# A change to a kernel

A Trainium2 kernel in raw Bass. Each change is traced through the code before it is run; then its result is given, and at the end why.

## The inputs

From the reference program:

~~~python
D_MODEL = 1024
BATCH = 1
SEQ = 512
DEPTH = 1
CTX_LEN = 256
GRID_W = 64
N_MIXERS = 2
EPS = 1e-6
N_MOD = 6
HG_EXPAND = 128
HG_HEADS = D_MODEL // HG_EXPAND
HG_DV = D_MODEL // HG_HEADS
HG_CHUNK = 64
N_HG_PROJ = 5
POOL_WINDOWS = (2, 4, 8, 16)
POOL_GROUPS = len(POOL_WINDOWS)
POOL_GDIM = D_MODEL // POOL_GROUPS
N_EXPERTS = 16
N_EXPERT_GROUPS = 4
EXPERTS_PER_GROUP = N_EXPERTS // N_EXPERT_GROUPS
TOP_K = 2
D_EXPERT = 256
DEPTH_2 = 2
CHUNK = 64
N_CONV_LAYERS = (DEPTH_2 + 1) // 2
N_GDN_LAYERS = DEPTH_2 // 2
CONV_WIDTH = 3
GDN_HEADS = 8
GDN_HEAD_DIM = D_MODEL // GDN_HEADS
GDN_QK_DIM = GDN_HEADS * GDN_HEAD_DIM
GDN_V_DIM = GDN_HEADS * GDN_HEAD_DIM
GDN_CONV_WIDTH = 4
GDN_IN_DIM = 2 * GDN_QK_DIM + 2 * GDN_V_DIM + 2 * GDN_HEADS
N_GROUPS = 8
EXPERTS_PER_GROUP_2 = 8
N_EXPERTS_2 = N_GROUPS * EXPERTS_PER_GROUP_2
D_EXPERT_2 = D_MODEL // 4
D_SHARED = D_MODEL // 2
MOE_BLOCK = 128
NORM_EPS = 1e-6
_drawn_inputs = setup_inputs
def setup_inputs(seed=0):
    out = dict(first_inputs(seed))
    for name, value in second_inputs(seed + 1).items():
        if name != "x":
            out[name + "_2"] = value
    return out
def setup_inputs(seed=0):
    import zlib
    import numpy as np
    out = dict(_drawn_inputs(seed))
    spreads = {}
    factors = {'ctx': 27.267,
     'c_ctx': 6.793,
     'hg_lb_bwd': 2.975,
     'gdn_norm_w_2': 14.11,
     'moe_group_b_2': 5.052,
     'moe_expert_b_2': 5.57,
     'hg_lb_fwd': 4.157}
    for name, (base, spread) in spreads.items():
        noise = np.random.default_rng([zlib.crc32(name.encode()), seed]).standard_normal(out[name].shape)
        drawn = base * np.exp(spread * noise) if base else spread * noise
        out[name] = __import__('jax').numpy.asarray(drawn.astype(out[name].dtype))
    for name, factor in factors.items():
        out[name] = (out[name] * factor).astype(out[name].dtype)
    return out
~~~

## The kernel

This version passes the check below. Parts that the changes do not touch are left out, as marked.

~~~python
F = 1024
NTOK = 512
NCTX = 256
EPS = 1e-6
class Dry:
    def __getattr__(self, name):
        return lambda *a, **k: self
    def __enter__(self):
        return self
    def __exit__(self, *a):
        return False
    def __gt__(self, other):
        return self
class Line:
    def __init__(self, name, sem, marks):
        self.name, self.sem, self.marks = name, sem, marks
    def begin(self, e):
        self.e, self.n, self.passed = e, 0, {}
    def mark(self, *label):
        self.n += 1
        if label:
            self.marks[label] = (self.sem, self.n)
        return self.sem, 1
    def here(self):
        return (self.sem, self.n)
    def end(self, name):
        self.marks["end", name, self.name] = self.here()
    def wait_ge(self, *marks):
        for m in marks:
            if m is not None and m[1] > self.passed.get(m[0], 0):
                self.e.wait_ge(m[0], m[1])
                self.passed[m[0]] = m[1]
    def skip(self, before):
        if before:
            self.e.wait_ge(self.sem, before)
        if self.n > before:
            self.e.sem_inc(self.sem, self.n - before)
class Arrive:
    def __init__(self, sem, marks):
        self.sem, self.marks, self.n = sem, marks, 0
    def next(self, *label):
        self.n += 1
        if label:
            self.marks[label] = (self.sem, 16 * self.n)
        return self.sem, 16
    def skip(self, e, before):
        if before:
            e.wait_ge(self.sem, 16 * before)
        if self.n > before:
            e.sem_inc(self.sem, 16 * (self.n - before))
class Turn:
    def __init__(self, which, held):
        self.which, self.held, self.n = list(which), held, 0
    def take(self, done):
        i = self.which[self.n % len(self.which)]
        self.n += 1
        before, self.held[i] = self.held.get(i), done
        return i, before
def program(nc, I, out):
# ... lines 60 to 71 left out
    def sb(name, shape, dt=f32):
        return ctx.enter_context(nc.sbuf_tensor(name, shape, dt))
    def sem(name):
        return ctx.enter_context(nc.semaphore(name))
    RINGN = 8
    second = {}
    AR0 = RINGN * 2048
    for at_, n in ((2048, 2 * 2048), (6 * 2048 + 1024, 1024), (AR0 + 30976, 1024), (2 * 2048, 2 * 2048), (4 * 2048, 4 * 2048), (AR0 + 23040, 2048), (AR0 + 29184, 512), *((AR0 + o, 4096) for o in (6144, 8192, 12288, 16384, 18432, 20480, 27136)),
                   *((AR0 + o, 6144) for o in (0, 17408, 23552))):
        with nc.sbuf_tensor(f"before{at_}", [128, at_], f32):
            with nc.sbuf_tensor(f"second{at_}", [128, n], f32r) as second[at_]:
                pass
    ring = sb("ring", [128, RINGN * 2048])
    ar = sb("arena", [128, 32256])
    ident, ones, triS, b64 = (sb(n, [128, 128]) for n in ("ident", "ones", "triS", "b64"))
    trib, onesb = (sb(n, [128, 128], bf16) for n in ("trib", "onesb"))
    mf = sb("mf", [128, 128])
    mfi, mbi = sb("mfi", [128, 128], i32), sb("mbi", [128, 128], i32)
    mbc, mbsc, idc = (sb(n, [128, 64]) for n in ("mbc", "mbsc", "idc"))
    levc = [sb(f"lev{n}", [128, 64]) for n in (8, 16, 32, 64)]
    smask = sb("smask", [128, 768])
    iota = sb("iota", [128, 128])
    thr = sb("thr", [128, 24])
    epsc = sb("epsc", [128, 2])
    tok1 = sb("tok1", [128, 4])
    tile128 = sb("tile128", [128, 4])
    wrt = sb("wrt", [128, 584])
    cols = sb("cols", [128, 512])
    sc = sb("sc", [128, 24])
    mod1 = sb("mod1", [128, 96])
    mod2 = sb("mod2", [128, 96])
    nrm = sb("nrm", [128, 64])
# ... lines 104 to 110 stand in the diff
        for s in shape:
            n *= s
        v = ar[:, off:off + n]
        if len(shape) == 1:
            return v
        names = "abcd"[:len(shape)]
        return v.rearrange(f"p ({' '.join(names)}) -> p {' '.join(names)}", **dict(zip(names, shape)))
    def part(off):
        return second[AR0 + off][:, :].rearrange("p (k n) -> p k n", k=8)
    def bc(a, *shape):
        return a.to_broadcast([a.shape[0], *shape])
    marks, bank_of, slot_of, pair_of = {}, {}, {}, {}
    state = {}
# ... lines 124 to 130 stand in the diff
    d_comb = [sem(f"d_comb{i}") for i in range(8)]
    d_over = [[sem(f"d_over{j}_{i}") for i in range(n)] for j, n in enumerate((8, 8, 8))]
    def at(*label):
        m = marks.get(label)
        if m is None and not state["dry"]:
            raise KeyError(label)
        return m
    def fresh(dry):
        state.clear()
        state["dry"] = dry
        state["slots"], state["banks"], state["pairs"] = {}, {}, {}
        state["ring"] = {i: Arrive(s, marks) for i, s in enumerate(d_ring + d_more)}
        state["d"] = {n: Arrive(s, marks) for n, s in d_sem.items()}
        state["comb"] = [Arrive(s, marks) for s in d_comb]
        state["over"] = [[Arrive(s, marks) for s in row] for row in d_over]
    def D(name):
        return state["d"][name]
    def banks(*which):
        return Turn(which, state["banks"])
    def slots(*which):
        return Turn(which, state["slots"])
# ... lines 152 to 155 left out
    def take(turn, *label, done=None):
        bank_of[label], before = turn.take(done or ("ev", *label))
        if before:
            P.wait_ge(at(*before))
# ... lines 160 to 166 left out
    def tr(o, i):
        return P.e.transpose(o, i, ident[:, :])
# ... lines 169 to 188 left out
    def cp(o, a, *label):
        V.wait_ge(V.here())
        V.e.tensor_copy(o, a).then_inc(*V.mark(*label))
    def recip(o, a, *label):
        V.wait_ge(V.here())
        V.e.reciprocal(o, a).then_inc(*V.mark(*label))
    def gtt(o, a, b, op, *label):
        G.wait_ge(G.here())
        G.e.tensor_tensor(o, a, b, op).then_inc(*G.mark(*label))
    def gcp(o, a, *label):
        G.wait_ge(G.here())
        G.e.tensor_copy(o, a).then_inc(*G.mark(*label))
    def fill(o, v, *label):
        G.wait_ge(G.here())
        G.e.memset(o, v).then_inc(*G.mark(*label))
    def sel(o, i, pattern, base, cm, *label, op=ALU.is_ge, fillv=0.0):
# ... lines 205 to 211 stand in the diff
        a = ring[:, s * 2048:s * 2048 + n] if s < RINGN else spare[:, 0:n] if s == SPARE else view(EXTRA[s], n)
        return a.rearrange("p (k n) -> p k n", k=k)
    def load(turn, src, k, done, *label, n=2048):
        slot_of[label], before = turn.take(done)
        if before:
            S.wait_ge(at(*before))
        S.e.dma_start(unit(*label, k=k, n=n), src).then_inc(*state["ring"][slot_of[label]].next("ld", *label))
    def cols_of(w, c0):
        return w[:, c0:c0 + 256].rearrange("(k p) n -> p k n", p=128)
    def load2(turn, src, *label):
        load(turn, src, 8, ("lo", *label), *label)
    def pair(*label):
        i = pair_of.get(label, 0)
        return [second[4 * 2048][:, (2 * i + j) * 2048:(2 * i + j + 1) * 2048].rearrange("p (k n) -> p k n", k=8) for j in range(2)]
    def high(done, *label):
        pair_of[label], before = state["pairs"]["turn"].take(done)
        A.wait_ge(at("ld", *label), at(*before) if before else None)
        act(pair(*label)[0], unit(*label), ACT.Copy, "hi", *label)
    def low(*label):
        hi, lo = pair(*label)
# ... lines 232 to 234 left out
        hi, lo = pair(*label)
# ... lines 236 to 243 left out
    xl = view(20480, 4, F)
    xc = view(24576, 2, F)
# ... lines 246 to 275 left out
    y_ds = {ne: nc.dram_tensor(f"y_d{ne}", ((ne + nov) * c_, F), f32, kind="Internal").ap()
            for ne, c_, nov in ((16, 64, 16),)}
    xn_d = nc.dram_tensor("xn_d", (NTOK, F), f32, kind="Internal").ap()
    x_d = nc.dram_tensor("x_d", (NTOK, F), f32, kind="Internal").ap()
# ... lines 280 to 313 left out
        G.e.iota(ioti, pattern=[[1, 128]], base=0, channel_multiplier=0).then_inc(*G.mark())
# ... lines 315 to 330 left out
        which = MODS[n // 24][1]
# ... lines 332 to 338 left out
    def mod_turn_pe(g, turn):
        b = take(turn, "modt", g)
        P.wait_ge(at("ev", "mod", g))
        for f in range(2):
            i = tr(b[:, f * 128:(f + 1) * 128], mrows[g % 2][:, f * 128:(f + 1) * 128])
# ... lines 344 to 358 left out
    def first_sp():
        S.e.dma_start(xc, I["ctx"][0].rearrange("(t p) d -> p t d", p=128)).then_inc(*D("xc").next("ld", "xc"))
        S.e.dma_start(xl, I["x"][0].rearrange("(t p) d -> p t d", p=128)).then_inc(*D("xl").next("ld", "xl"))
        S.wait_ge(at("stage0"))
        for j, r, src in STAGED:
            S.e.dma_start(stage[r:r + src.shape[0], j, :], src).then_inc(*D("stage").next("ld", "stage"))
        turn = slots(*range(8))
        for n in range(8):
            mod_sp(n, turn)
        S.wait_ge(at("ld", "mod", 6))
        load2(slots(1), cols_of(w_in, F), "v", 0)
        S.wait_ge(at("ld", "mod", 7))
        turn = slots(2, 3, 17, 18)
        for n in range(8, 12):
            mod_sp(n, turn)
        load2(slots(0), cols_of(w_in, F + 256), "v", 1)
        for o, src in ROWS:
            S.e.dma_start(o, src.partition_broadcast(128)).then_inc(*D("rows").next("ld", "rows"))
    def first_pe():
        turn = state["all"] = banks(0, 1, 2, 4, 5, 6, 7)
        b = take(turn, "cols")
        P.wait_ge(at("ident"), at("ld", "stage"))
        for j in range(4):
            i = tr(b[:, j * 128:(j + 1) * 128], stage[:, j, :])
        i.then_inc(*P.mark("ps", "cols"))
        def turned_x(k):
            b, b2 = take(turn, "hc", k), take(turn, "hl", k)
            P.wait_ge(at("xn"))
            for t in range(2):
                tr(b[:, t * 128:(t + 1) * 128], xc[:, t, k * 128:(k + 1) * 128])
            for t in range(4):
                i = tr(b2[:, t * 128:(t + 1) * 128], xl[:, t, k * 128:(k + 1) * 128])
# ... lines 391 to 423 left out
    def first_ac():
# ... lines 425 to 429 left out
        for t in range(6):
            act(view(19456, F), xc[:, t, :] if t < 2 else xl[:, t - 2, :], ACT.Square, accum_out=rs[:, t:t + 1])
        rsqrt(rs[:, 0:6], F, "rs")
# ... lines 433 to 441 left out
    v = view(6144, 6, F)
    sg = view(12288, 4, F)
    og = view(16384, 4, F)
# ... lines 445 to 448 left out
    zrow = view(16384, F)
    def value_sp():
        turn = slots(1, 0)
        for u in range(2, 4):
            load2(turn, cols_of(w_in, F + 256 * u), "v", u)
    def value_pe():
        turn = state["all"]
# ... lines 456 to 534 left out
    def value_gp():
# ... lines 536 to 538 left out
        for ne, c_, p in ((16, 64, 128),):
            o = y_ds[ne][ne * c_:, :]
            G.e.dma_start(o.rearrange("(t p) d -> p t d", p=p), bc(zrow[0:p].unsqueeze(1), o.shape[0] // p, F)).then_inc(*D("zero").next("zero"))
# ... lines 542 to 560 left out
    hraw = {key: ring[:, o:o + 1024].rearrange("p (k n) -> p k n", k=8)
# ... lines 562 to 567 left out
    def half_sp(key, h, done):
        c0 = {"q": 0, 0: 2 * F, 1: 3 * F}[key] + 128 * h
        S.wait_ge(at(*done))
        S.e.dma_start(hraw[key], w_in[:, c0:c0 + 128].rearrange("(k p) n -> p k n", p=128)).then_inc(*D(f"z{key}" if key != "q" else "zq").next("ld", "h", key, h))
# ... lines 572 to 576 left out
    def hgrn_sp():
# ... lines 578 to 581 left out
        turn = slots(0, 4)
# ... lines 583 to 585 left out
        for it in range(16):
            if it == 14:
                state["slots"].update({s_: ("ps", "z", 15) for s_ in (1, 2, 3)})
                load2(slots(1), cols_of(w_in, 4 * F), "g", 0)
# ... lines 590 to 596 left out
        hi, lo = h2p[7]
# ... lines 598 to 613 left out
        hi, lo = h2p[5]
# ... lines 615 to 620 left out
    def scores_pe(it):
        d, i_ = it % 2, it % 2
        turn = state["body"]
        ba, bb = take(turn, "kda", it), take(turn, "kdb", it)
        P.wait_ge(at("ve", it))
        for t in range(6):
            i = tr((ba if t < 4 else bb)[:, (t % 4) * 128:(t % 4) * 128 + 128], kd[i_][:, t * 128:(t + 1) * 128])
# ... lines 628 to 783 left out
        hi, lo = h2p[slot]
# ... lines 785 to 833 left out
    def states_ve(it):
# ... lines 835 to 838 left out
        before = None
        for s0 in (0, 4):
# ... lines 841 to 843 left out
            for x_, t in enumerate(some):
# ... lines 845 to 850 left out
                else:
                    stt(dst, before, dec[i][:, t:t + 1], kv, ALU.mult, ALU.add, *label)
                before = dst
# ... lines 854 to 902 left out
    def transposed2_pe(src, name, turn, stage):
        bs = [take(turn, name, k) for k in range(8)]
        for t in range(4):
            P.wait_ge(at("xn", stage, t))
            for k in range(8):
                i = tr(bs[k][:, t * 128:(t + 1) * 128], src[:, t, k * 128:(k + 1) * 128])
# ... lines 909 to 929 left out
    def row_gp(col, diag, name, *before):
        G.wait_ge(*before)
# ... lines 932 to 943 left out
        hi, lo = pair(name, u)
# ... lines 945 to 974 left out
    ab_d = nc.dram_tensor("ab_d", (3, 2, F), f32, kind="Internal").ap()
    abm = [small[:, 128:144], small[:, 144:160], small[:, 224:240]]
    oT = part(6144), part(20480)
    x = view(0, 4, F)
    grow = view(27136, F)
    tmpo = view(11264, 2, 2, 256)
    W_OUT = I["hg_w_out"][0]
    def gate_sp():
        turn = slots(0, 1)
        for u in range(3):
            load2(turn, cols_of(w_in, 4 * F + 256 * u + 256), "g", u + 1)
        load2(turn, cols_of(W_OUT, 0), "wo", 0)
        S.wait_ge(at("ps", "g", 3, 1))
        S.e.dma_start(x, I["x"][0].rearrange("(t p) d -> p t d", p=128)).then_inc(*D("x").next("ld", "x"))
        turn = slots(2, 3, 0)
# ... lines 990 to 993 left out
    def turn_gated_pe(u, turn):
        P.wait_ge(at("gated", u))
        for k in (2 * u, 2 * u + 1):
            b = take(turn, "oT", k)
            for t in range(4):
                i = tr(b[:, t * 128:(t + 1) * 128], og[:, t, k * 128:(k + 1) * 128])
            i.then_inc(*P.mark("ps", "oT", k))
    def gate_pe():
        turn = state["all"]
        gated_half_pe(hg2, "g", 0, 1, turn, latent)
        for u in range(1, 4):
            gated_pe(hg2, "g", u, turn, latent)
            if u == 2:
                row_pe(view(10240, F), "g1row", turn)
# ... lines 1008 to 1013 left out
        prep_pe(MO[0])
# ... lines 1015 to 1019 left out
    def gate_ve():
# ... lines 1021 to 1048 left out
        for u in range(2):
# ... lines 1050 to 1056 left out
            prep_ve(MO[0], u)
# ... lines 1058 to 1077 left out
                high(("ps", "wo", 0, 1), "wo", 0)
        turn_gated_ac(2)
        turn_gated_ac(3)
        tables()
        for u in range(3):
            high(("ps", "wo", u + 1, 1), "wo", u + 1)
    def gate_gp():
        G.end("hgrn")
        meet(G, "hgrn")
        row_gp(m1[:, 16:24, 0], view(10240, F), "g1row", at("gts"))
        G.wait_ge(G.here())
        for i, a in enumerate((ABS1[:, 32:48], abn[0][1], abn[1][1])):
            G.e.dma_start(ab_d[i].rearrange("s (k p) -> p s k", p=128), a.rearrange("p (s k) -> p s k", k=8),
                          allow_slow_non_contiguous=True).then_inc(*D("ab_d").next("ab_d"))
        G.wait_ge(at("ab_d"))
        for i, a in enumerate(abm):
            G.e.dma_start(a.rearrange("p (s k) -> p s k", k=8), ab_d[i].rearrange("s (p k) -> p s k", p=128),
# ... lines 1095 to 1101 stand in the diff
    AT = [view(22528 + 256 * i, 2, 128) for i in range(2)]
    YB = [view(23040 + 1024 * i, F) for i in range(2)]
    YP = [second[AR0 + 23040][:, 1024 * i:1024 * i + 1024] for i in range(2)]
    WT = second[AR0 + 29184][:, :]
    GROW, DIAG = view(25088, F), view(26112, F)
    SHA = view(27136, 4, 512)
    RTX = view(29768, 2048)
    RTY = view(31816, 64)
    FROW = view(27136, F)
    YG = [view(16384 + 1024 * t, F) for t in range(4)]
    def square(src, c, *label):
        act(DIAG, src, ACT.Square, accum_out=rs[:, c:c + 1])
        rsqrt(rs[:, c:c + 1], F, *label)
    def norm_x(name, t):
        A.wait_ge(at("sq2", name, t))
        act(XN[:, t, :], x[:, t, :], ACT.Copy, "xn", name, t, scale=rs[:, 4 + t:5 + t])
    def norm_mixed_ve(name, t):
        V.wait_ge(at("sq2", name, t))
        ts(XN[:, t, :].rearrange("q (k p) -> q k p", k=8), x[:, t, :].rearrange("q (p k) -> q k p", k=8), rs[:, 4 + t:5 + t], None, ALU.mult, None, "xn", name, t)
    def norm_x_ve(name, t):
        V.wait_ge(at("sq2", name, t))
# ... lines 1123 to 1129 left out
    def tiles_ac(name, first, after):
        for i in range(6):
            if i < 4:
                first(i)
            if 1 <= i <= 4:
                after(i - 1)
            if i >= 2:
                norm_x(name, i - 2)
    def again_ac(name, t):
        A.wait_ge(at("x", name, t))
        square(x[:, t, :], 4 + t, "sq2", name, t)
    def norm1_ac():
        for t in range(4):
            A.wait_ge(at("x1", t))
            square(x[:, t, :], 4 + t, "sq2", "h", t)
            if t == 3:
                h2T_ac(MO[0], 0)
        for t in range(1, 4):
            h2T_ac(MO[0], t)
    def norm1_ve():
        for t in range(4):
# ... lines 1151 to 1156 left out
            if t == 3:
                h2T_ve(MO[0], 0)
        h2T_ve(MO[0], 1)
        norm_mixed_ve("h", 3)
        for t in (2, 3):
            h2T_ve(MO[0], t)
# ... lines 1163 to 1189 left out
    def add_rows_ac(proj, name, m):
        for t in range(4):
# ... lines 1192 to 1196 left out
            rsqrt(rs[:, t:t + 1], F, "sq", name, t)
# ... lines 1198 to 1200 left out
    class Moe:
        def __init__(self, i, before, NE, ab_, weights, shared, gate_col, router):
            self.i, self.before, self.NE, self.ab, self.weights, self.shared = i, before, NE, ab_, weights, shared
            self.gate_col, self.router = gate_col, router
            self.G_, self.C, self.NTH, self.NOV = (2, 64, 7, 16) if i == 0 else (4, 32, 15, 32)
            self.W = self.C
            self.NS, self.NV = NE // self.G_, self.NOV // self.G_
            self.NB = self.NS + self.NV
            self.NP = self.NS + (0 if i else 4)
            self.y_d, self.NY = y_ds.get(NE), (NE + self.NOV) * self.C
# ... lines 1211 to 1214 left out
            self.hs2 = [slice(self.W * h, self.W * h + self.W) for h in range(self.G_)]
            tmp, NB, NOV = self.tmp, self.NB, self.NOV
            self.R = self.G_ * self.C
# ... lines 1218 to 1230 left out
            self.pp, self.ee, self.oo, self.bb, self.ff, self.hh, self.rr, self.uu = (tmp(4, 2) for _ in range(8))
# ... lines 1232 to 1235 left out
            self.tz, self.idx = tmp(NB), tmp(NB).bitcast(i32)
            self.ei, self.eii, self.nvi = tmp(NOV), tmp(NOV).bitcast(i32), tmp(1).bitcast(i32)
            self.ybuf = [view(o + 1024 * j, F) for o, k in ((16384, 4), (14336, 2), (29768, 2)) for j in range(k)]
# ... lines 1239 to 1241 left out
            self.after = ("ps", {"h": "wo", "c": "co", "g": "go"}[before], 3, 1)
# ... lines 1243 to 1250 left out
    MO = [Moe(0, "h", 16, abm[0], (I["moe_w_gate"][0], I["moe_w_up"][0], I["moe_w_down"][0]), None, m1[:, 40:48, 0], [I["router_w"]])]
    for i in range(2):
        MO.append(Moe(i + 1, "cg"[i], 64, abm[i + 1], (I["moe_w_gate_2"][i], I["moe_w_up_2"][i], I["moe_w_down_2"][i]),
# ... lines 1254 to 1267 left out
    def overflow(m, line, count, body, *arrivals):
        def rest(j):
            body(m.NS + j)
            if j + 1 < m.NV:
                maybe(line, count > m.G_ * (j + 1), lambda: rest(j + 1), *arrivals)
        j0 = m.NP - m.NS
        maybe(line, count > m.G_ * j0, lambda: rest(j0), *arrivals)
    def router_sp(m):
        if m.i:
            S.wait_ge(at("ps", "L", m.i - 1))
        c = 0
        for src in m.router:
            n = src.shape[1]
            S.e.dma_start(m.wr[:, :, c:c + n], src.rearrange("(p k) n -> p k n", p=128), allow_slow_non_contiguous=True).then_inc(*D(f"router{m.i}").next("router", m.i))
            c += n
    def moe_load(m, turn, n, ws, hs_=None):
        if n >= m.NS:
            extra_load(m, turn, n, ws)
            return
        for w in ws:
            for h in hs_ or range(m.G_):
                load(turn, m.weights[w][m.G_ * n + h].rearrange("(p k) n -> p k n", p=128), (8, 8, 2)[w], done_with(m, n, w), "m", m.i, n, w, h)
    def extra_load(m, turn, n, ws):
        S.wait_ge(at("ei", m.i))
        for w in ws:
            for h in range(m.G_):
                src, j = None, m.G_ * (n - m.NS) + h
                if not state["dry"]:
                    e = S.e.value_load(m.eii[0:1, j:j + 1], min_val=0, max_val=m.NE - 1)
# ... lines 1297 to 1300 left out
    def moe_load_more(m, turn, n, count):
        apart = {(0, 0): 8, (0, 1): 11, (1, 0): 13} if m.shared and n == m.NS else {}
        if apart:
            state["slots"][13] = ("ps", "sd", m.i, 3, 1)
        for w in range(3):
            for h in range(m.G_):
                j = m.G_ * (n - m.NS) + h
                wt, k = m.weights[w], (8, 8, 2)[w]
                mine = slots(apart[w, h]) if (w, h) in apart else turn
                arrive = state["ring"][mine.which[mine.n % len(mine.which)]]
                def fetch():
                    src = None
                    if not state["dry"]:
                        e = S.e.value_load(m.eii[0:1, j:j + 1], min_val=0, max_val=m.NE - 1)
                        src = wt[bass.ds(e, 1)].rearrange("a (p k) n -> p (a k) n", p=128)
                    load(mine, src, k, done_with(m, n, w), "m", m.i, n, w, h)
                if h:
                    maybe(S, count > j, fetch, arrive)
                else:
                    fetch()
    SIDE = (1, 2, 1, 2, 2, 1, 2, 1, 0, 2, 2, 2, 2)
    def side_steps(n):
        return SIDE[n] if n < len(SIDE) else 0
    def piece_sp(m, q):
        p, w, h = q // 4, q // 2 % 2, q % 2
        src = m.shared[w][:, 256 * p:256 * p + 256].rearrange("(p h k) n -> p h k n", h=2, k=4)[:, h]
        load(slots(15 + h), src, 4, ("ps", "sh", m.i, p, w, h), "sh", m.i, p, w, h, n=1024)
    def shared_down_sp(m, j):
        load(slots((11, 8)[j]), m.shared[2][256 * j:256 * j + 256, :].rearrange("(k p) n -> p k n", p=128), 2, ("ps", "sd", m.i, 3, 1), "sd", m.i, j)
    def expert_sp(m, turn, n, w, h):
# ... lines 1331 to 1337 stand in the diff
            expert_sp(m, turn, 0, w, h)
        for q in range(2):
            piece_sp(m, q)
        for n, w, h in ((0, 1, 2), (0, 1, 3), (1, 0, 0), (1, 0, 1)):
            expert_sp(m, turn, n, w, h)
        S.wait_ge(at("xn_d", m.i), at("ps", "h2T", m.i, 3, 1))
        expert_sp(m, slots(9), 1, 0, 2)
        expert_sp(m, slots(10), 1, 0, 3)
        expert_sp(m, slots(14), 1, 1, 0)
        for q in range(2, 4):
            piece_sp(m, q)
        for h in range(1, 4):
            expert_sp(m, turn, 1, 1, h)
    def moe_sp(m, turn):
# ... lines 1352 to 1357 stand in the diff
            S.wait_ge(at("xn_d", m.i), at("ps", "h2T", m.i, 3, 1))
            moe_load(m, slots(9, 10), 0, (2,))
            moe_load(m, slots(17, 18), 2, (0,))
            moe_load(m, slots(8), 2, (1,), (0,))
            moe_load(m, turn, 2, (1,), (1,))
        for n in range(m.NP):
            if m.shared and 2 <= n <= 5:
                piece_sp(m, n + 2)
            if m.shared and n in (6, 8):
                if n == 6:
                    state["slots"][11] = ("tokf2", m.i)
                else:
                    state["slots"][8] = ("ps", "sh", m.i, 1, 1, 1)
                shared_down_sp(m, n // 8)
            if n > 1 or n and m.shared:
                moe_load(m, turn, n - 1, (2,))
            if (0 if m.shared else 1) < n < m.NP - 1:
                moe_load(m, turn, n + 1, (0, 1))
        count = count_of(m, S)
# ... lines 1377 to 1383 stand in the diff
                S.e.dma_start(out[0, t * 128:(t + 1) * 128, :], x[:, t, :]).then_inc(*D("out").next("out"))
        elif m.shared:
            S.wait_ge(at("ps", "cm", m.i, m.NB - 1, 3, 1))
        else:
            S.wait_ge(at("comb", m.i, 7))
    def turn_pe(m, n):
        turn = state["units"]
# ... lines 1391 to 1397 stand in the diff
        b2 = take(turn, "gu", m.i, n, 0), take(turn, "gu", m.i, n, 1)
        P.wait_ge(at("ev", "ta", m.i, n), at("ev", "tb", m.i, n))
        for w, b in enumerate(b2):
            P.wait_ge(*(at("ld", "m", m.i, n, w, h) for h in range(m.G_)))
            us = [unit("m", m.i, n, w, h) for h in range(m.G_)]
            for k in range(8):
                for h in range(m.G_):
                    i = mm(b[m.hs2[h], 0:256], XGT[n % 2][:, k, m.C * h:m.C * h + m.W], us[h][:, k, :], k == 0, k == 7)
            i.then_inc(*P.mark("ps", "gu", m.i, n, w))
            if between and w == 0:
                next(between, None)
    def hidden_pe(m, n):
        b = take(state["units"], "hid", m.i, n)
        P.wait_ge(at("ev", "gu", m.i, n, 1))
        for f in range(2):
            i = tr(b[:, f * 128:(f + 1) * 128], AA[n % 2][:, f * 128:(f + 1) * 128])
        i.then_inc(*P.mark("ps", "hid", m.i, n))
    def down_pe(m, n):
        turn = state["units"]
        b2 = take(turn, "down", m.i, n, 0), take(turn, "down", m.i, n, 1)
        P.wait_ge(at("ev", "hid", m.i, n), *(at("ld", "m", m.i, n, 2, h) for h in range(m.G_)))
        us = [unit("m", m.i, n, 2, h, k=2) for h in range(m.G_)]
        for f, b in enumerate(b2):
            for k in range(2):
                for h in range(m.G_):
# ... lines 1423 to 1433 left out
        turn = state["side"]
# ... lines 1435 to 1456 left out
    def prep_pe(m):
        b = take(state["all"], "crow", m.i)
        P.wait_ge(at("bb", m.i), at("router", m.i))
# ... lines 1460 to 1462 left out
    def prep_ve(m, step):
        if step == 0:
            V.wait_ge(at("ld", "abp"))
            cp(BB[m.i], bc(m.ab[:, 8:16].unsqueeze(2), 8, 128), "bb", m.i)
# ... lines 1467 to 1492 left out
    def tokens_pe(m, name, n0, n1):
        b = take(state["units"], name, m.i, done=({"tok": "idx", "tok2": "idx2"}[name] if m.i == 0 else {"tok": "tokf", "tok2": "tokf2"}[name], m.i))
# ... lines 1495 to 1508 left out
    def moe_pe(m):
        some, state["units"], state["side"] = banks(*range(7)), *((banks(*range(5), 7), banks(5, 6)) if m.shared else (banks(*range(6)), banks(6, 7)))
        take(banks(7), "L", m.i)
        for t in range(4):
            b2 = take(some, "h2T", m.i, t, 0), take(some, "h2T", m.i, t, 1)
            P.wait_ge(at("xn", m.before, t))
            for k in range(8):
                i = tr(b2[k // 4][:, (k % 4) * 128:(k % 4) * 128 + 128], XN[:, t, k * 128:(k + 1) * 128])
# ... lines 1517 to 1525 left out
        tokens_pe(m, "tok", 0, m.NS)
# ... lines 1527 to 1531 left out
        for n in range(m.NP):
# ... lines 1533 to 1536 left out
            if m.shared and n == 0:
                shares_pe(m, "share", m.NS)
            if n:
                hidden_pe(m, n - 1)
            if m.shared is None and n + 1 < m.NP:
# ... lines 1542 to 1544 left out
            if m.shared and n + 1 < m.NP:
                turn_pe(m, n + 1)
            if m.shared and n == m.NP - 1:
# ... lines 1548 to 1550 left out
            if n == 1:
                tokens_pe(m, "tok2", m.NS, m.NB)
# ... lines 1553 to 1558 left out
        count = count_of(m, P)
        if m.shared is None:
            hidden_pe(m, m.NP - 1)
        down_pe(m, m.NP - 1)
# ... lines 1563 to 1569 left out
        overflow(m, P, count, one)
# ... lines 1571 to 1639 left out
    def unit_of(m):
# ... lines 1641 to 1643 left out
        V.e.tensor_single_scalar(hi, hi, m.G_ - 1, ALU.bitwise_and).then_inc(*V.mark())
        cp(m.ff, hi)
        tt(m.uu, m.ee, m.ff, ALU.subtract)
        ts(m.uu, m.uu, 1.0 / m.G_, None, ALU.mult, None)
        ts(m.ff, m.ff, float(m.C), None, ALU.mult, None)
# ... lines 1649 to 1659 left out
    def index_ve(m, name, n0, n1, label):
# ... lines 1661 to 1663 left out
        stt(m.idx[0:m.R, n0:n1], b, -1.0, m.tz[0:m.R, n0:n1], ALU.add, ALU.add, label, m.i)
        if m.shared:
            stt(m.tz[:, n0:n1], b, -1.0, m.tz[:, n0:n1], ALU.add, ALU.add, {"idx": "tokf", "idx2": "tokf2"}[label], m.i)
# ... lines 1667 to 1678 left out
    def route_ve(m):
# ... lines 1680 to 1715 left out
        unit_hots(m, 0, m.NS)
# ... lines 1717 to 1724 left out
        ts(m.bb, m.pp, float(m.C), None, ALU.is_ge, None)
        stt(m.rr, m.bb, 1000.0, m.pp, ALU.mult, ALU.add)
        row_hots(m, "ohtok", m.i)
        index_ve(m, "tok", 0, m.NS, "idx")
# ... lines 1729 to 1752 left out
    def more_places_ve(m, step):
# ... lines 1754 to 1767 left out
        elif step == 1:
            pp, ee, oo, bb, ff = m.pp, m.ee, m.oo, m.bb, m.ff
            big = RTX[:, 1024:1024 + 8 * NTH].rearrange("p (e n) -> p e n", n=NTH)
            tt(big, bc(f8(pp).unsqueeze(2), 8, NTH), bc(m.th.unsqueeze(1), 8, NTH), ALU.is_ge)
            red(f8(bb), big, ALU.add)
            stt(pp, bb, -float(m.C), pp, ALU.mult, ALU.add)
            ts(ff, bb, 1.0, None, ALU.min, None)
            stt(oo, bb, float(NE - 1), oo, ALU.add, ALU.add)
# ... lines 1776 to 1778 left out
            if m.i == 0:
                stt(m.yi, ee, float(m.C), pp, ALU.mult, ALU.add, "yi", m.i)
            unit_of(m)
            unit_hots(m, m.NS, m.NB)
# ... lines 1783 to 1786 left out
        elif step == 2:
            big = RTX[:, 0:NOV * NE].rearrange("p (j e) -> p j e", e=NE)
            V.wait_ge(at("ps", "tok2", m.i))
            if m.shared:
                share_ve(m, "share2", m.NS, m.NB)
# ... lines 1792 to 1795 left out
            index_ve(m, "tok2", m.NS, m.NB, "idx2")
            if m.shared:
                columns_ve(m, m.NS, m.NB)
# ... lines 1799 to 1801 left out
    def moe_ve(m):
# ... lines 1803 to 1808 left out
        if m.shared:
            shares_ve(m, "share", m.NS)
            columns_ve(m, 0, m.NS)
# ... lines 1812 to 1814 left out
        for n in range(m.NP):
# ... lines 1816 to 1818 left out
            if m.shared and n == 0:
                share_ve(m, "share", 0, m.NS)
            if n:
                hidden_ve(m, n - 1)
            if m.shared is None and n + 1 < m.NP:
# ... lines 1824 to 1826 left out
            if m.shared and n + 1 < m.NP:
                turn_ve(m, n + 1)
            if m.shared and n == m.NP - 1:
# ... lines 1830 to 1835 left out
        count = count_of(m, V)
        if m.shared is None:
            hidden_ve(m, m.NP - 1)
        down_ve(m, m.NP - 1)
# ... lines 1840 to 1847 left out
        overflow(m, V, count, one)
# ... lines 1849 to 1881 left out
    def down_ac(m, n):
        if m.shared:
            for f in range(2):
                A.wait_ge(at("ps", "down" if f else "down0", m.i, n), at("ps", "cm", m.i, n - 1, 3, 1) if n else at("ev", "share", m.i), at("ev", "share2", m.i) if n >= m.NS else None)
# ... lines 1886 to 1888 left out
        A.e.dma_start(m.y_d[128 * n:128 * n + 128, :], YB[n % 2]).then_inc(*D(f"y{n % 2}").next("y", m.i, n))
# ... lines 1890 to 1897 left out
    def h2T_ac(m, t):
        A.wait_ge(at("xn", m.before, t))
        A.e.dma_start(xn_d[128 * t:128 * t + 128, :], XN[:, t, :]).then_inc(*D(f"xn_d{m.i}").next("xn_d", m.i))
        A.wait_ge(at("ps", "h2T", m.i, t, 1))
        act(H2T[:, 4:8, t * 128:(t + 1) * 128], bank("h2T", m.i, t, 1).rearrange("p (k s) -> p k s", s=128), ACT.Copy, "ev", "h2T", m.i, t, 1)
    def moe_ac(m):
# ... lines 1904 to 1919 left out
        for n in range(m.NP):
# ... lines 1921 to 1923 left out
            if n == m.NP - 1:
# ... lines 1925 to 1927 left out
            if m.shared is None and n + 1 < m.NP:
# ... lines 1929 to 1931 left out
            if m.shared and n + 1 < m.NP:
# ... lines 1933 to 1937 left out
        count = count_of(m, A)
        down_ac(m, m.NP - 1)
        def one(n):
            turn_ac(m, n)
            gate_up_ac(m, n)
            tables()
            down_ac(m, n)
        overflow(m, A, count, one, D("y0"), D("y1"))
        name = f"m{m.i}"
        def first(t):
            A.wait_ge(at("ev", "cm", m.i, m.NB - 1, t, 1) if m.shared else at("mix", m.i, t))
            square(x[:, t, :] if m.i == 0 else XN[:, t, :], t, "sq", name, t)
        if m.i == 0:
            tiles_ac(name, first, lambda t: again_ac(name, t))
            return
        first(0)
        for t in range(4):
            if t < 3:
                first(t + 1)
# ... lines 1957 to 1966 stand in the diff
        G.wait_ge(at(*m.after))
        fill(m.M[:, 4:5], 0.0, "mz", m.i)
        for o in XG:
            fill(o, 0.0, "zx", m.i)
        if m.i == 0:
            G.wait_ge(at("sq2", m.before, 3))
            row_gp(m.gate_col, DIAG, ("row", m.i))
        for n in range(m.NP):
            gather_gp(m, n)
            if n == 5 and m.shared:
                G.wait_ge(at("sq2", m.before, 3), at("ps", "gu", m.i, 1, 1))
                row_gp(m.gate_col, DIAG, ("row", m.i))
            if n == 6 and m.i == 0:
                row_gp(colD[:, 64:72], DIAG, "frow", at("ps", ("row", m.i), 1))
        count = count_of(m, G)
        overflow(m, G, count, lambda n: gather_gp(m, n))
# ... lines 1983 to 1989 left out
        for i in range(8):
            G.e.indirect_dma_start(
                out=m.ybuf[i], out_offset=None, in_=m.y_d, in_offset=bass.IndirectOffsetOnAxis(ap=m.yi[:, i // 2, i % 2:i % 2 + 1], axis=0),
# ... lines 1993 to 1996 left out
    y2 = part(8192), part(12288)
# ... lines 1998 to 2009 left out
    def conv_sp():
        turn = slots(0, 1, 2, 3)
        for n, (p, s) in enumerate(TODO):
            load2(turn, cols_of(wc, F * s + 256 * p), "cv", n)
        for u in range(4):
            load2(turn, cols_of(I["conv_out_w_2"][0], 256 * u), "co", u)
        state["slots"].update({s: ("ps", "co", 3, 1) for s in (4, 5, 6, 7)})
    def conv_pe():
        turn = state["all"]
        transposed2_pe(XN, "c0", turn, "m0")
        for n, (p, s) in enumerate(TODO):
# ... lines 2021 to 2031 left out
            if n == 2:
                prep_pe(MO[1])
        for u in range(2):
            gated_pe(y2, "co", u, turn, lambda k: (at("hi", "y2", k), at("lo", "y2", k)))
        gated_tiles_pe(y2, "co", turn, lambda k: (at("hi", "y2", k), at("lo", "y2", k)))
    def conv_ve():
        low("cv", 0)
        transposed2_ve(hc2, "c0", abn[0][0], H2T)
        for n in weights_of(CVS, lambda w: low(*w)):
# ... lines 2041 to 2043 left out
            for f in range(2):
# ... lines 2045 to 2052 left out
                elif s == 0:
                    V.wait_ge(at("ps", "cv", n, f))
                    tt(y, y, b, ALU.mult, "ev", "cv", n, f)
                    V.wait_ge(at("hi", "y2", ft))
                    tt(y2[1][:, ft, :], y, y2[0][:, ft, :].bitcast(f32), ALU.subtract, "lo", "y2", ft)
            if n == 1:
                prep_ve(MO[1], 0)
            if n == 3:
                prep_ve(MO[1], 1)
# ... lines 2062 to 2066 left out
        add_rows_ve("co", "c", MO[1])
    def conv_ac():
        A.wait_ge(at("ps", "down", 0, MO[0].NB - 1))
# ... lines 2070 to 2072 left out
        for n in weights_of(CVS, lambda w: high(last_of(w), *w)):
# ... lines 2074 to 2076 left out
            for f in range(2):
# ... lines 2078 to 2081 left out
                elif s == 0:
                    A.wait_ge(at("ev", "cv", n, f))
                    act(y2[0][:, ft, :], YT[:, ft, :], ACT.Copy, "hi", "y2", ft)
# ... lines 2085 to 2090 left out
        add_rows_ac("co", "c", MO[1])
# ... lines 2092 to 2114 left out
    tl, rtl = Place(ar, 30720, 32256), Place(ring, 3 * 2048, 8 * 2048)
    GR, RR = tl(512), tl(512)
    osq = view(30720, 8, 128)
    baT, ba = tl(128), tl(4, 16)
# ... lines 2119 to 2137 left out
    graw = [ring[:, 1024 * i:1024 * i + 1024].rearrange("p (k n) -> p k n", k=8) for i in range(2)]
# ... lines 2139 to 2142 left out
    def gates_first_pe():
        turn = state["all"]
# ... lines 2145 to 2150 left out
        b = take(state["all"], "ba")
# ... lines 2152 to 2156 left out
        i.then_inc(*P.mark("ps", "ba"))
        return U
    def gates_pe():
        turn = state["all"]
        yield
        b = take(turn, "bat")
        P.wait_ge(at("ev", "ba"))
        tr(b[:, 0:128], baT).then_inc(*P.mark("ps", "bat"))
        yield
        yield
        prep_pe(MO[2])
# ... lines 2168 to 2176 left out
    def gates_first_ve():
        V.wait_ge(at("ps", "cm", 1, MO[1].NB - 1, 3, 1), at("passed", 1), V.here())
# ... lines 2179 to 2183 left out
    def gates_ve():
        V.wait_ge(at("ps", "ba"))
        cp(baT, bank("ba")[:, 0:128], "ev", "ba")
        yield
        V.wait_ge(at("ps", "bat"))
        cp(ba, bank("bat")[:, 0:128].rearrange("p (t n) -> p t n", n=32)[:, :, 0:16], "ev", "bat")
        tt(gg, ba[:, :, 8:16], bc(ROWV["dt"].unsqueeze(1), 4, 8), ALU.add, "gg0")
# ... lines 2191 to 2200 left out
        prep_ve(MO[2], 0)
# ... lines 2202 to 2209 left out
        prep_ve(MO[2], 1)
# ... lines 2211 to 2213 left out
    def gates_first_ac():
        A.wait_ge(at("x", "m1", 3))
        A.e.dma_start(x_d.rearrange("(t p) d -> p t d", p=128), x).then_inc(*D("x_d").next("x_d"))
# ... lines 2217 to 2220 left out
    def gates_ac():
        yield
        A.wait_ge(at("ev", "bat"))
        act(beta, ba[:, :, 0:8], ACT.Exp, "be", scale=-1.0)
# ... lines 2225 to 2268 left out
    def heads_sp():
        for j, (s, h) in enumerate(GW):
            S.wait_ge(at("lo", "gw", j - 2) if j > 1 else at(*state["slots"][0]))
            c0 = F * s + 128 * h
            S.e.dma_start(graw[j % 2], wi[:, c0:c0 + 128].rearrange("(k p) n -> p k n", p=128)).then_inc(*D(f"z{j % 2}").next("ld", "gw", j))
# ... lines 2274 to 2320 left out
        turn, T = state["sol"], Ts[i % 2]
# ... lines 2322 to 2390 left out
        hi, lo = gparts[j % 2]
# ... lines 2392 to 2480 left out
    def high_unit(j):
        A.wait_ge(at("ld", "gw", j), at("ps", "pre", j - 2) if j > 1 else at(*state["before gdn"][j]))
# ... lines 2483 to 2572 left out
    Sp = [ring[:, 2048 + 1024 * i:3072 + 1024 * i] for i in range(2)]
    Sd = ring[:, 4096:5120]
    vn = [ring[:, 5120 + 512 * i:5632 + 512 * i].rearrange("p (i d) -> p i d", d=128) for i in range(2)]
# ... lines 2576 to 2584 left out
    def out_turn_pe(q, i, turn):
        b = take(turn, "oT2", q, i, done=("oz", q, i))
        for n in range(4):
            o = tr(b.rearrange("p (g n c) -> p g n c", n=4, c=64)[:, :, n, :], oR[:, 4 * q + n, i, :])
        o.then_inc(*P.mark("ps", "oT2", q, i))
    def out_pe(u, p):
        hi, lo = pair("go", u)
# ... lines 2592 to 2599 left out
    def chunks_pe():
# ... lines 2601 to 2626 left out
        state["banks"].update({0: ("vn", 7, 0), 1: ("vn", 7, 1), 2: ("ev", "rc", 7, 0), 3: ("ev", "rc", 7, 1), 4: ("s", 7, 0), 5: ("s", 7, 0), 6: ("s", 7, 1), 7: ("s", 7, 1)})
        turn = state["all"] = banks(4, 5, 6, 7, 0, 1, 2, 3)
# ... lines 2629 to 2660 left out
    def chunks_ve():
# ... lines 2662 to 2700 left out
        add_rows_ve("go", "g", MO[2])
    def chunks_ac():
# ... lines 2703 to 2725 left out
        add_rows_ac("go", "g", MO[2])
# ... lines 2727 to 2733 left out
    def gdn_sp():
        S.e.dma_start(WBA[:, :, 0:16], wi[:, 4096:4112].rearrange("(k p) n -> p k n", p=128), allow_slow_non_contiguous=True).then_inc(*D("wba").next("ld", "wba"))
        state["before gdn"] = [state["slots"][s_] for s_ in (1, 2)]
        heads_sp()
        w_out = I["gdn_out_w_2"][0]
        state["slots"][0] = ("lo", "gw", 31)
        load2(slots(0), cols_of(w_out, 0), "go", 0)
        S.wait_ge(*(at("end", "heads", o) for o in ("pe", "ve", "ac", "gp")))
        state["slots"][3] = None
        turn = slots(3, 0)
        for u in range(1, 4):
            load2(turn, cols_of(w_out, 256 * u), "go", u)
        S.wait_ge(at("lo", "oT2", 1, 3))
        S.e.dma_start(x, x_d.rearrange("(t p) d -> p t d", p=128)).then_inc(*D("x2").next("ld", "x2"))
        state["slots"].update({s_: ("ps", "rc", 7, 1) for s_ in (1, 2)})
        state["slots"].update({s_: ("ps", "go", 3, 1) for s_ in (4, 5, 6, 7)})
    def sync(e):
        S.begin(e)
        first_sp()
        router_sp(MO[0])
        value_sp()
# ... lines 2755 to 2765 stand in the diff
        value_pe()
        hgrn_pe()
        gate_pe()
        moe_pe(MO[0])
        conv_pe()
        moe_pe(MO[1])
        heads_pe()
        chunks_pe()
        moe_pe(MO[2])
    def vector(e):
        V.begin(e)
        first_ve()
        value_ve()
        hgrn_ve()
        gate_ve()
        norm1_ve()
        moe_ve(MO[0])
        conv_ve()
        moe_ve(MO[1])
        heads_ve()
        chunks_ve()
        moe_ve(MO[2])
    def scalar(e):
# ... lines 2789 to 2794 left out
        moe_ac(MO[0])
        conv_ac()
        moe_ac(MO[1])
        heads_ac()
        chunks_ac()
        moe_ac(MO[2])
        e.wait_ge(d_sem["out"], 16 * D("out").n)
    def gpsimd(e):
# ... lines 2803 to 2807 left out
        moe_gp(MO[0])
        conv_gp()
        moe_gp(MO[1])
        heads_gp()
        chunks_gp()
        moe_gp(MO[2])
    fresh(True)
    for engine in (sync, tensor, vector, scalar, gpsimd):
        engine(Dry())
    fresh(False)
    block = ctx.enter_context(nc.Block())
    block.sync(sync)
    block.tensor(tensor)
    block.vector(vector)
    block.gpsimd(gpsimd)
    block.scalar(scalar)
    ctx.close()
_INS = ["x", "c", "ctx", "c_ctx", "w_mod", "b_mod", "norm1_g", "norm2_g", "hg_w_in", "hg_lb_fwd", "hg_lb_bwd",
        "hg_gnorm", "hg_w_out", "router_w", "router_b", "moe_w_gate", "moe_w_up", "moe_w_down", "final_g", "c_2",
        "ada_w_2", "ada_b_2", "norm_w_2", "conv_in_w_2", "conv_w_2", "conv_out_w_2", "gdn_in_w_2", "gdn_conv_w_2",
        "gdn_a_log_2", "gdn_dt_bias_2", "gdn_norm_w_2", "gdn_out_w_2", "moe_group_w_2", "moe_group_b_2",
        "moe_expert_w_2", "moe_expert_b_2", "moe_w_gate_2", "moe_w_up_2", "moe_w_down_2", "shared_w_gate_2",
        "shared_w_up_2", "shared_w_down_2", "shared_gate_w_2"]
def kernel(**inputs):
    import numpy as np
# ... lines 2833 to 2839 stand in the diff
        arrays[f"in_{name}"] = a
        aps[name] = nc.dram_tensor(f"in_{name}", a.shape, mybir.dt.from_np(a.dtype), kind="ExternalInput").ap()
    out = nc.dram_tensor("out_0", (1, NTOK, F), mybir.dt.float32, kind="ExternalOutput").ap()
    program(nc, aps, out)
    r = run_bass_kernel_spmd(nc, [arrays], core_ids=[0])
    return r.results[0]["out_0"]
~~~

## The check

Each version is built for the chip and then run in the instruction-level simulator with its race detector on. The run must end, and the outputs must be finite and agree with the reference within bounds. A version can fail by a data race, a semaphore race, a deadlock, NaN or inf, wrong values, a read of memory that it has not written, or a refusal by the build. The simulator fills memory that was never written with NaN and refuses most reads of bytes that still belong to an earlier tile.

## Change 1, to the kernel above

~~~diff
--- before.py
+++ after.py
@@ -104,7 +104,7 @@
     small = sb("small", [128, 256])
     lbc = sb("lbc", [128, 80])
     vec = sb("vec", [128, 432])
-    spare = sb("spare", [128, 2048])
+    spare = sb("spare", [128, 3072])
     PS = ctx.enter_context(nc.psum_tensor("PS", [128, 8, 512], f32))
     def view(off, *shape):
         n = 1
@@ -124,7 +124,7 @@
     P, V, A, G = (Line(n, sem(n + "_done"), marks) for n in ("pe", "ve", "ac", "gp"))
     S = Line("sp", None, marks)
     d_ring = [sem(f"d_ring{i}") for i in range(8)]
-    d_more = [sem(f"d_more{i}") for i in range(12)]
+    d_more = [sem(f"d_more{i}") for i in range(13)]
     names_of_loads = ("xc", "xl", "stage", "rows", "z0", "z1", "zq", "x", "wba", "x2", "router0", "router1", "router2",
                       "xn_d0", "xn_d1", "xn_d2", "y0", "y1", "xg0", "xg1", "xg2", "x_d", "out", "zero", "ab_d", "abp")
     d_sem = {n: sem("d_" + n) for n in names_of_loads}
@@ -205,7 +205,7 @@
         G.wait_ge(G.here())
         G.e.affine_select(out=o, in_=i, pattern=pattern, compare_op=op, fill=fillv,
                           base=base, channel_multiplier=cm).then_inc(*G.mark(*label))
-    EXTRA = {8: 14336, 9: 4096, 10: 6144, 11: 29768, 12: 23040, 13: 27136, 14: 25088, 15: 14336, 16: 15360, 17: 8192, 18: 10240}
+    EXTRA = {8: 14336, 9: 4096, 10: 6144, 11: 29768, 12: 23040, 13: 27136, 14: 25088, 15: 14336, 16: 15360, 17: 8192, 18: 10240, 20: 17408}
     SPARE = 19
     def unit(*label, k=8, n=2048):
         s = slot_of.get(label, 0)
@@ -1095,7 +1095,7 @@
                           allow_slow_non_contiguous=True).then_inc(*D("abp").next("ld", "abp"))
     XN, H2T = view(4096, 4, F), view(8192, 8, 512)
     RT0 = 12288
-    XG = [view(16384 + 1024 * i, F) for i in range(3)]
+    XG = [view(16384, F), spare[:, 2048:3072]]
     XGT = [view(19456 + 1024 * i, 8, 128) for i in range(2)]
     SG = [view(21504 + 256 * i, 256) for i in range(2)]
     AA = [view(22016 + 256 * i, 256) for i in range(2)]
@@ -1331,7 +1331,7 @@
         load(turn, m.weights[w][m.G_ * n + h].rearrange("(p k) n -> p k n", p=128), 8, done_with(m, n, w), "m", m.i, n, w, h)
     def begin_sp(m, turn):
         free = ("ps", "cv", 11, 1) if m.i == 1 else ("ps", "rc", 7, 1)
-        state["slots"].update({12: free, 13: free, 14: ("sq2", m.before, 3), 15: m.after, 16: m.after, 9: None, 10: None})
+        state["slots"].update({12: free, 13: free, 20: ("lo", "y2", 7) if m.i == 1 else m.after, 14: ("sq2", m.before, 3), 15: m.after, 16: m.after, 9: None, 10: None})
         expert_sp(m, slots(12), 0, 0, 0)
         expert_sp(m, slots(13), 0, 0, 1)
         for w, h in ((0, 2), (0, 3), (1, 0), (1, 1)):
@@ -1352,6 +1352,7 @@
         if m.shared:
             begin_sp(m, turn)
         else:
+            state["slots"][20] = m.after
             moe_load(m, turn, 0, (0, 1))
             moe_load(m, turn, 1, (0, 1))
             state["slots"].update({8: m.after, 9: None, 10: None, 17: ("ps", "L", m.i), 18: ("ps", "L", m.i)})
@@ -1377,7 +1378,7 @@
         moe_load(m, turn, m.NP - 1, (2,))
         if m.i < 2:
             router_sp(MO[m.i + 1])
-        overflow(m, S, count, lambda n: moe_load_more(m, turn, n, count), *(state["ring"][i] for i in (*range(8), SPARE, *((8, 11, 13) if m.shared else ()))))
+        overflow(m, S, count, lambda n: moe_load_more(m, turn, n, count), *(state["ring"][i] for i in (*range(8), SPARE, 20, *((8, 11, 13) if m.shared else ()))))
         if m.i == 2:
             for t in range(4):
                 S.wait_ge(at("x", "m2", t))
@@ -1391,7 +1392,7 @@
         ba, bb = take(turn, "ta", m.i, n), take(turn, "tb", m.i, n)
         P.wait_ge(at("xg", m.i, n))
         for k in range(8):
-            i = tr((ba, bb)[k // 4][:, (k % 4) * 128:(k % 4) * 128 + 128], XG[n % 3][:, k * 128:(k + 1) * 128])
+            i = tr((ba, bb)[k // 4][:, (k % 4) * 128:(k % 4) * 128 + 128], XG[n % 2][:, k * 128:(k + 1) * 128])
         i.then_inc(*P.mark("ps", "turn", m.i, n))
     def gate_up_pe(m, n, between=None):
         turn = state["units"]
@@ -1957,10 +1958,10 @@
             if m.i == 1:
                 again_ac(name, t)
     def gather_gp(m, n):
-        d = D(f"xg{n % 3}") if n < m.NP else state["over"][m.i][n - m.NS]
-        G.wait_ge(at("idx" if n < m.NS else "idx2", m.i), at("xn_d", m.i), at("zx", m.i), at("ps", "turn", m.i, n - 3) if n > 2 else None)
+        d = D(f"xg{n % 2}") if n < m.NP else state["over"][m.i][n - m.NS]
+        G.wait_ge(at("idx" if n < m.NS else "idx2", m.i), at("xn_d", m.i), at("zx", m.i), at("ps", "turn", m.i, n - 2) if n > 1 else None)
         G.e.indirect_dma_start(
-            out=XG[n % 3][0:m.G_ * m.C], out_offset=None, in_=xn_d,
+            out=XG[n % 2][0:m.G_ * m.C], out_offset=None, in_=xn_d,
             in_offset=bass.IndirectOffsetOnAxis(ap=m.idx[0:m.G_ * m.C, n:n + 1], axis=0),
             bounds_check=NTOK - 1, oob_is_err=False).then_inc(*d.next("xg", m.i, n))
     def moe_gp(m):
@@ -2755,11 +2756,11 @@
         hgrn_sp()
         gate_sp()
         state["slots"].update({s: ("ps", "wo", 3, 1) for s in (4, 5, 6, 7)})
-        moe_sp(MO[0], slots(SPARE, 4, 5, 6, 7, 0, 1, 2, 3))
+        moe_sp(MO[0], slots(SPARE, 20, 4, 5, 6, 7, 0, 1, 2, 3))
         conv_sp()
-        moe_sp(MO[1], slots(SPARE, 0, 1, 2, 3, 4, 5, 6, 7))
+        moe_sp(MO[1], slots(SPARE, 20, 0, 1, 2, 3, 4, 5, 6, 7))
         gdn_sp()
-        moe_sp(MO[2], slots(SPARE, 1, 2, 3, 0, 4, 5, 6, 7))
+        moe_sp(MO[2], slots(SPARE, 1, 2, 3, 0, 4, 5, 6, 7, 20))
     def tensor(e):
         P.begin(e)
         first_pe()
@@ -2833,7 +2834,7 @@
     import concourse.bacc as bacc
     from concourse import mybir
     from concourse.bass_utils import run_bass_kernel_spmd
-    nc = bacc.Bacc("TRN2", target_bir_lowering=False, num_devices=1, dynamic_dma_scratch_size=8192)
+    nc = bacc.Bacc("TRN2", target_bir_lowering=False, num_devices=1, dynamic_dma_scratch_size=4096)
     arrays, aps = {}, {}
     for name in _INS:
         a = np.ascontiguousarray(inputs[name])
~~~

### Trace

**Step 1. The hunks.**
- `spare` grows from 2048 to 3072 f32 columns.
- `d_more` goes from 12 to 13 semaphores.
- `EXTRA` gains slot 20 at arena column 17408 (to 19456).
- `XG` shrinks from three arena tiles (16384..19456) to `view(16384, F)` and `spare[:, 2048:3072]`.
- `begin_sp` sets the holder of slot 20: `("lo","y2",7)` for m=1, `m.after` for m=2. `moe_sp` sets `m.after` for m=0.
- The S `overflow` arrivals gain ring entry 20.
- `turn_pe` reads `XG[n % 2]`.
- `gather_gp` uses `xg{n % 2}`, waits for turn n-2, and writes `XG[n % 2]`.
- The three `slots(...)` lists gain 20.
- The DMA scratch goes from 8192 to 4096.

**Step 2. SBUF space.** The margin may be thin, so it is added in bytes per partition.
- ring 65536 + arena 129024 = 194560.
- ident, ones, triS, b64: 2048, giving 196608. trib, onesb 512: 197120. mf 512: 197632. mfi, mbi 1024: 198656. mbc, mbsc, idc 768: 199424. lev 1024: 200448. smask 3072: 203520. iota 512: 204032.
- thr 96, epsc 8, tok1 16, tile128 16: 204168. wrt 2336: 206504. cols 2048: 208552. sc 96: 208648. mod1, mod2 768: 209416. nrm 256: 209672. small 1024: 210696. lbc 320: 211016. vec 1728: 212744.
- spare was 8192: 220936. Now it is 12288: 225032.

The Trainium skill (SBUF page) gives 224 KiB active, 229376 bytes. Reading the scratch argument as bytes per partition, the old limit is about 221,000 and the new one about 225,100, with little left in either. The two changes cancel exactly. The `second` tensors are released before `ring`; the highest ends at 16384+23552+6144 = 46080 columns and adds nothing at the end.

**Step 3. Is a 4096-byte scratch enough for the Pool queue?** At 16 bytes a descriptor, that is 256 entries per ring partition. A gather moves 128 rows, 8 per engine. The zero store covers 1024 rows, 64 per engine if one row is one descriptor. The worst printed one is `ab_d`: 128·16 = 2048 single elements, 128 per engine plus one for completion. Each fits alone. Three `ab_d` stores in a row make about 387, above 256 but below the old 512. Whether the ring reclaims entries while later DMAs are issued is not printed, and the Trainium skill does not say what the builder checks. This stays a residual risk.

**Step 4. Two-deep gather.** n=0: XG[0], `xg0` to 16. n=1: XG[1], `xg1` to 16. n=2: waits `("ps","turn",m,0)`, then XG[0], `xg0` to 32. PE marks turn 0 only after `P.wait_ge(at("xg", m.i, 0))`, so `xg0` is at its full 16 before the next gather increments it, and the transposes have finished reading. n=7 waits turn 5. At n=NP (12 or 16) the semaphore becomes `over[n-NS]` (index 4 for m=0, 0 otherwise), and the wait is turn NP-2. No two gathers in flight share a semaphore or buffer. `xg2` simply gets no use here. XG[1] is the same partition range and dtype, legal as a DMA target and for PE.

**Step 5. Who writes XG[1] first?** `for o in XG: fill(o, 0.0, "zx", m.i)` zeroes both tiles, and every gather waits `at("zx", m.i)`. Rows skipped by the bounds check therefore hold zeros or an older finite row. In m=1 and m=2 the fills follow `G.wait_ge(at(*m.after))`, a PE mark later than all earlier turns. Slot SPARE uses `spare[:, 0:n]` with n at most 2048, disjoint from 2048..3072.

**Step 6. Can the shorter lookahead deadlock?** In shared layers G does gather 5, then `row_gp`. Gather 5 now needs turn 3, issued by PE in its n=2 trip. `row_gp` already needs `("ps","gu",m,1,1)`. In m=0 `frow` follows gather 6, needing turn 4, from the n=3 trip. PE would have to consume those rows before these trips to close a cycle; its row-consuming lines are left out. They show no printed cycle.

**Step 7. Semaphore index.** `state["ring"]` enumerates 8+13 = 21 semaphores, indices 0..20, so ring[20] exists. The printed total, 4+21+26+8+24 = 83, is far below 256. When overflow is skipped, `Arrive.skip` must also raise slot 20's count; the added 20 in the arrivals does it. Inside `moe_load_more`, `arrive` is taken from `mine.which[...]`, so it picks ring[20] when the turn stands there.

**Step 8. Slot 20 rotation.** m=0: loads go SPARE, 20, 4, 5, then 6, 7, 0, 1, and so on. Slot 20 first waits for ("ps","wo",3,1); everything the `wo` matmuls need was issued in `gate_sp`. m=1: (0,2) on SPARE, (0,3) on 20, (1,0) on 0, (1,1) on 1. m=2: 20 is the tenth taken. Each reuse waits for the prior reader's mark through `held`, and that reader waited for the load, so arrivals on `ring[20]` never mix.

**Step 9. Are columns 17408..19456 free at those marks?** m=0: `og` spans 16384..20480. It is read by PE in `turn_gated_pe`, before `wo`; `m.after` follows. m=2 also uses `m.after`. In the old code G filled this same range after only that wait, so late V or A users would already have raced with it. m=1 is new: the load may begin at `lo y2 7`, ahead of ("ps","co",3,1). That mark follows the product and subtraction of the final feature tile, whose input waits for PE's `cv` result. V issues it last for `y`. The placements of `YT` and `hc2`, and any scratch of `conv_gp`, are left out, so full confirmation is impossible. The special label does fit a `YT` whose last reader is that subtraction.

**Step 10. Later writers of the range.** In m=0 `ybuf[1]` and `ybuf[2]` cover 17408..19456. They gather rows of `y_d`, whose stores A issues after each `down`; G's exact waits there are left out. Completion of the last store implies all PE weight reads are over, and `ybuf[4]`, `ybuf[5]` over slot 8 rest on the same chain. `conv_ac` waits ("ps","down",0,NB-1); `gates_first_ve` waits the last `cm` of m=1, after all `down` products. XGT begins at 19456, where slot 20 ends; XG[0] ends at 17408, where it begins.

**Step 11. Weighing.** No printed line breaks an order, a count or the space limit. The riskiest new access is the m=1 load into slot 20 before `co` ends, closed as far as visible by `20: ("lo", "y2", 7)`. A race there, or a refusal over the smaller scratch, remain the ways to fail. The forecast is a pass.

Verdict before the run: it passes the check (chance of passing: 77 in 100).

### Result

The version passed the check. It also gave the right result on a Trainium2 chip.

## Why change 1 passed

A near version failed with a data race:

~~~text
RaceCondition: Single-core race (core 0)
WRITE(arena) without proper synchronization with prior op READ(second32768) which is PE instruction #9731, but this WRITE is only synchronized with PE instructions through #9723. The current op is SDMA packets on HWDGE queue of SP (qSPDynamicHW) engines 0,1,2,3,4,5,6,7,8,9,10,11,12,13,14,15 (#471 on engine 0).
Prior Instruction I-18497 :  PE Matmult out=[dt.float32@PS_set+3584:[[4096, 128], [1, 256]]] in=[dt.float32r@second8192_set+512:[[8192, 128], [1, 256]], dt.float32r@second32768_set+1280:[[4096, 128], [1, 128]]] start_tensor_calc=False stop_tensor_calc=False tile_size=(128, 128) tile_position=(0, 0) 
[cut]
~~~

From that version to this one:

~~~diff
--- before.py
+++ after.py
@@ -1332,5 +1332,5 @@
     def begin_sp(m, turn):
         free = ("ps", "cv", 11, 1) if m.i == 1 else ("ps", "rc", 7, 1)
-        state["slots"].update({12: free, 13: free, 20: ("lo", "y2", 7) if m.i == 1 else free, 14: ("sq2", m.before, 3), 15: m.after, 16: m.after, 9: None, 10: None})
+        state["slots"].update({12: free, 13: free, 20: ("lo", "y2", 7) if m.i == 1 else m.after, 14: ("sq2", m.before, 3), 15: m.after, 16: m.after, 9: None, 10: None})
         expert_sp(m, slots(12), 0, 0, 0)
         expert_sp(m, slots(13), 0, 0, 1)
@@ -2761,5 +2761,5 @@
         moe_sp(MO[1], slots(SPARE, 20, 0, 1, 2, 3, 4, 5, 6, 7))
         gdn_sp()
-        moe_sp(MO[2], slots(SPARE, 20, 1, 2, 3, 0, 4, 5, 6, 7))
+        moe_sp(MO[2], slots(SPARE, 1, 2, 3, 0, 4, 5, 6, 7, 20))
     def tensor(e):
         P.begin(e)
~~~

Slot 20 (`20: 17408`) gives SP weight loads arena columns 17408 to 19456, where `XG` tiles stood. The easiest break is m.i == 2. `second` at 32768 is AR0 + 16384, so it aliases arena columns 16384 to 20480. The message's matmul reads it at +1280, columns 17664 to 17792, inside slot 20. Its output offset 3584 is bank 7, and its other operand lies in `second8192`, the buffer `pair` returns. That makes it likely a "go" projection matmul reading the split `oT2`.

The near version freed slot 20 with `free`, which is `("ps", "rc", 7, 1)` there. It took the slot second, so SP's DMA was ordered only through PE #9723 while #9731 still read. The passing line has `else m.after`, that is `("ps", "go", 3, 1)`, the projection's last mark. In the kernel before the change, `G.wait_ge(at(*m.after))` protected the same columns ahead of the `XG` fills.

Moving 20 to the end of the MO[2] list keeps the later wait off SP's first loads (purpose inferred). For m.i == 1, `("lo", "y2", 7)` held in the simulator. The two-deep gather holds by `at("ps", "turn", m.i, n - 2) if n > 1`. The deciding rule comes from code and message: a slot's free mark, or a wait that SP has already passed, must follow the last access through every alias.

The trace in hindsight. The forecast was right. Step 9 decided it: m.i == 2 uses `m.after`, and G already filled these columns after that wait alone. It did not name the `second32768` alias that the near version hit.

Step 2 is false at "the highest ends at 16384+23552+6144 = 46080 columns": the entry `(AR0 + 30976, 1024)` ends at 16384 + 30976 + 1024 = 48384. That is 193536 bytes, still below the total, so the sum of 225032 stands.

Step 3's scratch doubt is settled by the build, the simulator and the chip run. Steps 6, 9 (m.i == 1) and 10 rested partly on left-out lines; the pass shows no deadlock or race there.

To carry over. When a load slot is placed on freed arena columns, list every alias (such as `view`, `part`, `second`) over those columns in each layer, and check that the slot's free mark, or a wait that SP has already passed, follows the last access to any of them, by any engine or DMA.
